# A change to a kernel

A Trainium2 kernel in raw Bass. Each change is traced through the code before it is run; then its result is given, and at the end why.

## The inputs

From the reference program:

~~~python
D_MODEL = 1024
BATCH = 1
SEQ = 256
DEPTH = 2
DEC_BATCH = 8
DEC_SEQ = 1
PAST_LEN = 1024
PAGE_SIZE = 128
BRANCH_W = D_MODEL // 2
HEAD_DIM = 64
ROPE_THETA = 500000.0
EPS = 1e-6
NEG = -1e30
FORCE = 1e9
Q_BLOCK = 128
HG_HEADS = 4
HG_K = BRANCH_W // HG_HEADS
HG_V = BRANCH_W // HG_HEADS
HG_CHUNK = 64
DSA_HEADS = BRANCH_W // HEAD_DIM
DSA_KV_HEADS = 2
IDX_HEADS = 8
IDX_DIM = 64
DSA_TOPK = 256
NSA_HEADS = BRANCH_W // HEAD_DIM
NSA_KV_HEADS = 2
CMP_BLOCK = 32
CMP_STRIDE = 16
CMP_HIDDEN = HEAD_DIM
SEL_BLOCK = 64
SEL_TOPN = 16
WINDOW = 512
DSA_KV_W = DSA_KV_HEADS * HEAD_DIM
NSA_KV_W = NSA_KV_HEADS * HEAD_DIM
IN_SPLITS = (
    HG_HEADS * HG_K, HG_HEADS * HG_K, HG_HEADS * HG_V, BRANCH_W,
    DSA_HEADS * HEAD_DIM, DSA_KV_W, DSA_KV_W, IDX_HEADS * IDX_DIM, IDX_DIM, IDX_HEADS, BRANCH_W,
    NSA_HEADS * HEAD_DIM, NSA_KV_W, NSA_KV_W, NSA_KV_W, NSA_KV_W, NSA_KV_W, NSA_KV_W, NSA_HEADS * 3, BRANCH_W,
    D_MODEL, D_MODEL, D_MODEL,
)
def setup_inputs(seed: int = 0) -> dict:
    key = jax.random.key(seed)
    ks = jax.random.split(key, 20)
    nrm = lambda k, shape, scale: scale * jax.random.normal(k, shape, jnp.float32)
    n_pages = PAST_LEN // PAGE_SIZE
    n_used = DEC_BATCH * n_pages
    n_phys = n_used + (n_used + 3) // 4
    page_table = jax.random.permutation(ks[2], n_phys)[:n_used].reshape(DEC_BATCH, n_pages).astype(jnp.int32)
    wc = min(WINDOW, PAST_LEN)
    return {
        'x_prompt': nrm(ks[0], (BATCH, SEQ, D_MODEL), 1.0),
        'x_sample': nrm(ks[1], (DEC_BATCH, DEC_SEQ, D_MODEL), 1.0),
        'cache_kv': nrm(ks[3], (DEPTH, n_phys, PAGE_SIZE, CACHE_W), 1.0),
        'page_table': page_table,
        'state_win': nrm(ks[4], (DEPTH, DEC_BATCH, wc, WIN_W), 1.0),
        'state_hgrn': nrm(ks[5], (DEPTH, DEC_BATCH, HG_HEADS, HG_K, HG_V), 0.3),
        'norm_g': 1.0 + nrm(ks[6], (DEPTH, D_MODEL), 0.02),
        'w_in': nrm(ks[7], (DEPTH, D_MODEL, IN_COLS), D_MODEL ** -0.5),
        'hgrn_lb_logits': nrm(ks[8], (DEPTH, HG_HEADS * HG_K), 0.5),
        'hgrn_onorm_g': 1.0 + nrm(ks[9], (DEPTH, HG_HEADS * HG_V), 0.02),
        'dsa_qk_norm_g': 1.0 + nrm(ks[10], (DEPTH, 2, HEAD_DIM), 0.02),
        'dsa_idx_k_norm_g': 1.0 + nrm(ks[11], (DEPTH, IDX_DIM), 0.02),
        'nsa_qk_norm_g': 1.0 + nrm(ks[12], (DEPTH, 4, HEAD_DIM), 0.02),
        'nsa_cmp_pe': nrm(ks[13], (DEPTH, 2, CMP_BLOCK, HEAD_DIM), 0.1),
        'nsa_cmp_w1': nrm(ks[14], (DEPTH, 2, CMP_BLOCK * HEAD_DIM, CMP_HIDDEN), (CMP_BLOCK * HEAD_DIM) ** -0.5),
        'nsa_cmp_b1': nrm(ks[15], (DEPTH, 2, CMP_HIDDEN), 0.01),
        'nsa_cmp_w2': nrm(ks[16], (DEPTH, 2, CMP_HIDDEN, HEAD_DIM), CMP_HIDDEN ** -0.5),
        'w_branch': nrm(ks[17], (DEPTH, 3, BRANCH_W, D_MODEL), BRANCH_W ** -0.5),
        'w_out': nrm(ks[18], (DEPTH, D_MODEL, D_MODEL), D_MODEL ** -0.5),
    }
def setup_inputs(seed=0):
    import zlib
    import numpy as np
    out = dict(_drawn_inputs(seed))
    spreads = {}
    factors = {'hgrn_onorm_g': 5.776,
     'dsa_qk_norm_g': 7.088,
     'dsa_idx_k_norm_g': 6.094,
     'nsa_qk_norm_g': 4.405,
     'nsa_cmp_pe': 5.228,
     'nsa_cmp_b1': 43.758}
    for name, (base, spread) in spreads.items():
        noise = np.random.default_rng([zlib.crc32(name.encode()), seed]).standard_normal(out[name].shape)
        drawn = base * np.exp(spread * noise) if base else spread * noise
        out[name] = jnp.asarray(drawn.astype(out[name].dtype))
    for name, factor in factors.items():
        out[name] = (out[name] * factor).astype(out[name].dtype)
    return out
~~~

## The kernel

This version passes the check below. Parts that the changes do not touch are left out, as marked.

~~~python
import numpy as np
import concourse.bass as bass
from concourse import mybir
from contextlib import ExitStack
F32 = mybir.dt.float32
I32 = mybir.dt.int32
ALU = mybir.AluOpType
ACT = mybir.ActivationFunctionType
AXX = mybir.AxisListType.X
D = 1024
LP = 256
NS = 8
LT = LP + NS
DEPTH = 2
PAST = 1024
# ... lines 16 to 18 left out
HD = 64
NH = 8
KD = D // 128
TOPK_P, TOPK_S = 64, 256
CB, CS = 32, 16
NCP = (LP - CB) // CS + 1
NCS = (PAST - CB) // CS + 1
SB = 64
NSEL = PAST // SB + 1
# ... lines 28 to 32 left out
ROWS = NS * NH
NU = NS * 4
ST = CS // 2
# ... lines 36 to 38 left out
NPAIR = NS // 2
# ... lines 40 to 76 left out
SQUARES = {GROUPS[n][0] + i: (b, i, n) for n, b in (("k", 0), ("dq", 1), ("nq", 0)) for i in range(GROUPS[n][1])}
# ... lines 78 to 98 left out
JOB_AT, LAST_JOB, NJOB = {}, {}, 0
# ... lines 100 to 219 left out
K_CMP, K_DSA, K_SEL, NKEY = 0, 2 * ST * 2 * NPB8, 2 * ST * 2 * NPB8 + PAGE, 2 * ST * 2 * NPB8 + 2 * PAGE
PAGE_PARTS = {"keys": (0, 128, NKEY), "vals": (128 * NKEY, 128, 256), "index": (128 * (NKEY + 256), HD, PAGE)}
NPAGE = 128 * (NKEY + 256) + HD * PAGE
def page_blocks(cache_kv):
    n = cache_kv.shape[1]
    cmp = cache_kv[..., 320:576].reshape(DEPTH, n, NPB8, ST, 2, 2, 2, HD)
    cmp = cmp.transpose(0, 1, 4, 7, 5, 3, 2, 6).reshape(DEPTH, n, 128, K_DSA)
# ... lines 227 to 239 left out
def hybrid_step(nc, x_cols, pages_kv, page_table, state_win, win_k, win_v, state_hgrn, weights, small_w, cmp_w1,
                const, gate_rows, y_cols, z_keys, z_vals, p_hgrn, s_win, s_hgrn):
    ctx = ExitStack()
    with ctx:
# ... lines 244 to 295 left out
        HVs, HK, od, dqk, FQ = at(11680, 128), at(11808, 128), at(11936, 128), at(12064, NS), at(12192, 4, ROWS)
# ... lines 297 to 313 left out
        S = at(14112, NS, 4, 128)
# ... lines 315 to 322 left out
        PT = (at(21280, 2, 512), at(16128, 2, 1024))
# ... lines 324 to 342 left out
        CV = at(25836, NS, 128)
        so = at(23312, 2, 512)
        o3 = at(26860, 4, 4, NS)
        PTc = at(26988, ROWS)
        sc4 = at(27052, 64)
        dr = at(27116, 64)
# ... lines 349 to 371 left out
        def K(name, rows=128):
            o, w = CONST[name]
            return cst[0:rows, o:o + w]
        ident, head_ones, ones = K("ident"), K("head_ones"), K("ones")
        lvl = K("levels").rearrange("p (l t) -> p l t", l=8).bitcast(I32)
        causal = K("causal")
        ps = ctx.enter_context(nc.psum_tensor("ps", [128, 8, 512], F32))
# ... lines 379 to 389 left out
            def mark(self, step):
                assert self.steps[self.done % len(self.steps)] == step, (step, self.steps, self.done)
                self.done += 1
                return 1
# ... lines 394 to 409 left out
        proj_ready, proj_free = sem("proj_ready"), sem("proj_free")
# ... lines 411 to 430 left out
        LV = list(range(9))
        hg_a = Steps("hg_a", ["gates", "ln"] + [f"e {i}" for i in LV] + ["far", "o", "kfT", "kd", "sfin", "od", "odT", "sq", "ln ss", "rs"])
        hg_v = Steps("hg_v", ["f", "d 0"] + sum([[f"d {i + 1}"] * (i < 8) + [f"m {i}"]
                     + ([f"a {i - 1}"] if i else ["a diag"]) * (i <= 7) for i in LV], []) + ["fq", "vd", "dqk", "sn 0", "sn 1"])
        hg_p = Steps("hg_p", ["a diag"] + [f"a {i}" for i in range(8)] + ["o", "kfT", "kd", "sfin", "qk", "od", "kv 0", "odT", "kv 1", "ss"])
# ... lines 436 to 451 left out
        dc_p = Steps("dc_p", ["w 0", "w 1", "w 2", "w 3", "new", "s cmp", "t cmp", "imp", "group imp", "PT", "oT"])
        dc_v = Steps("dc_v", [f"sum {p}" for p in range(NPAIR)] + ["s cmp", "n cmp", "imp", "drop", "masked", "new p", "scaled", "ev"])
        dc_a = Steps("dc_a", ["hb 0"] + sum([[f"hid {p}", f"c {p}", f"hb {p + 1}"] for p in range(NPAIR - 2)], [])
# ... lines 455 to 462 left out
        halves = (slice(0, HD), slice(HD, 128))
        HEADS = (0, 4, 1, 5, 2, 6, 3, 7)
        eight = [slice(32 * h, 32 * h + NS) for h in range(4)]
        all4 = slice(0, 96 + NS)
# ... lines 467 to 497 left out
        def page_numbers(engine, odd, seqs=range(NS)):
# ... lines 499 to 509 left out
        def load_keys(engine, l, u, odd, pages, sequences=(0, 1)):
# ... lines 511 to 529 left out
        def _(sp):
# ... lines 531 to 533 left out
            for l in range(DEPTH):
                l1 = bass.ds(l, 1)
                def send(name):
# ... lines 537 to 540 left out
                    if at_ >= NSLOT:
# ... lines 542 to 544 left out
                        elif old in SLAB_OF:
                            sp.wait_ge(proj_ready, l * NJOB + LAST_JOB[old])
# ... lines 547 to 629 left out
                sp.wait_ge(dc_p.sem, dc_p(l, "group imp"))
# ... lines 631 to 640 left out
        def _(pool):
# ... lines 642 to 646 left out
            for l in range(DEPTH):
# ... lines 648 to 660 left out
                pool.wait_ge(hg_a.sem, hg_a(l, "sfin"))
# ... lines 662 to 665 left out
                for u, h2 in enumerate(halves):
                    for kv, z in enumerate((Z_NCK, Z_NCV)):
                        for g, h in enumerate(halves):
# ... lines 669 to 711 left out
        def _(pe):
            mm = nc.tensor.matmul
            def keep_busy(bank, n):
                for _ in range(n):
                    mm(ps[:, bank, 0:LT], idle[:, 0:128], idle, start=True, stop=True)
# ... lines 717 to 723 left out
            for l in range(DEPTH):
                def project(name, only=None):
# ... lines 726 to 730 left out
                    for j, job in enumerate(jobs):
# ... lines 732 to 747 left out
                        pe.wait_ge(proj_free, l * NJOB + (n + 1))
# ... lines 749 to 754 left out
                        elif job[0] == "S":
                            heads = [slab_view(f"hi{i // 2}")[:, :, 128 * (i % 2):128 * (i % 2) + 128] for i in range(4)]
                            for k in range(KD):
                                for i in range(4):
                                    last = mm(ps[eight[i], n % 2, 0:128], hT[:, k, seq_cols], heads[i][:, k, :], start=(k == 0), stop=(k == KD - 1))
# ... lines 760 to 771 left out
                def seven(i):
# ... lines 773 to 780 left out
                    elif i == 1:
                        pe.wait_ge(proj_free, l * NJOB + JOB_AT["dkv", 1] + 1 + 2)
# ... lines 783 to 799 left out
                    elif i == 6:
                        pe.wait_ge(proj_free, l * NJOB + JOB_AT["nq1", 1] + 1 + 2)
# ... lines 802 to 813 left out
                def group(step):
# ... lines 815 to 826 left out
                for name in FRONT[1:]:
# ... lines 828 to 836 left out
                    else:
                        group(name)
                seven(6)
                group("ss nq")
# ... lines 841 to 845 left out
                for t in range(3):
                    n = 128 if t < 2 else NS
                    cols = slice(t * 128, t * 128 + n)
                    for i, z in enumerate((Z_DV, Z_NSV, Z_NWV)):
                        last = nc.tensor.transpose(ps[0:n, 2 + t, 128 * i:128 * i + 128], Z[:, z, cols], ident)
# ... lines 851 to 853 left out
                for t in range(2):
                    last = nc.tensor.transpose(ps[:, 2, t * NH:t * NH + NH], Z[0:NH, Z_IW, t * 128:t * 128 + 128], ident[0:NH, 0:NH])
                last.then_inc(pidx_p.sem, pidx_p.mark("iw"))
                def dots(n):
# ... lines 858 to 860 left out
                    r, j, bank = halves[h // 4], h % 4, 4 + n % 2
                    mm(ps[:, bank, 0:128], Z[r, Z_IQ + j, 0:128], Z[r, Z_IK, 0:128], start=True, stop=True)
                    mm(ps[:, bank, 128:384], Z[r, Z_IQ + j, 128:256], Z[r, Z_IK, 0:256], start=True, stop=True)\
                        .then_inc(pidx_p.sem, pidx_p.mark(f"dot {n}"))
                def key_scores(pair):
                    for i in range(2):
                        pe.wait_ge(ik_in[pair][i], (l + 1) * NPG * 16)
                    for i, h2 in enumerate(halves):
# ... lines 869 to 877 left out
                for h2 in halves:
# ... lines 879 to 898 left out
                last.then_inc(hg_p.sem, hg_p.mark("a diag"))
                project("hi1", 0)
                key_scores(3)
                def level_blocks(i):
                    if i < 5:
                        return [(h, h) for h in halves]
                    if i == 5:
                        return [(slice(r, r + 32), slice(r + 32, r + 64)) for r in (0, 64)]
                    return [(halves[0], halves[1])]
                def level(i):
# ... lines 909 to 915 left out
                            for h in range(4):
                                for s, q in level_blocks(i):
                                    x = m[:, h, t * 128 + s.start:t * 128 + s.stop]
                                    y = m[:, h, t * 128 + q.start:t * 128 + q.stop]
                                    last = mm(ps[s, b + t, h * 128 + q.start:h * 128 + q.stop], x, y, start=True, stop=True)
                    else:
                        for h in range(4):
                            last = mm(ps[:, 6, h * 128:h * 128 + 128], m[:, h, 0:128], m[:, h, 128:256], start=True, stop=True)
                    last.then_inc(hg_p.sem, hg_p.mark(f"a {i}"))
                level(0)
                project("hi1", 1)
                gates = iter(GATE_JOBS)
                mixes = iter(range(NMIX))
                def arrived(name):
# ... lines 930 to 942 stand in the diff
                    pe.wait_ge(mx_a.sem, mx_a(l, f"m {n}"))
                pe.wait_ge(sidx_a.sem, sidx_a(l, "relu"))
                for q in range(4):
                    h2 = halves[q // 2]
                    last = mm(ps[eight[q], 7, 0:NQ], iwS[h2], RI[h2, (q % 2) * NQ:(q % 2) * NQ + NQ], start=True, stop=True)
                last.then_inc(sidx_p.sem, sidx_p.mark("flat"))
                for i in range(1, 8):
                    level(i)
                    project(*next(gates))
                project(*next(gates))
                pe.wait_ge(hg_v.sem, hg_v(l, "a 6"))
                pe.wait_ge(sidx_v.sem, sidx_v(l, "flat"))
                pe.wait_ge(hg_a.sem, hg_a(l, "far"))
                pe.wait_ge(proj_free, l * NJOB + JOB_AT["hi1", 0] + 4)
# ... lines 957 to 961 left out
                last.then_inc(hg_p.sem, hg_p.mark("o"))
# ... lines 963 to 965 left out
                for t in range(2):
                    for h in range(4):
                        last = nc.tensor.transpose(ps[:, 2 + t, h * 128:h * 128 + 128], kf[:, h, t * 128:t * 128 + 128], ident)
                last.then_inc(hg_p.sem, hg_p.mark("kfT"))
                for h in range(4):
                    last = mm(ps[eight[h], 5, 0:128], kT[:, h, seq_cols], ident, start=True, stop=True)
                last.then_inc(hg_p.sem, hg_p.mark("kd"))
                project(*next(gates))
                pe.wait_ge(hg_a.sem, hg_a(l, "kfT"))
# ... lines 975 to 979 left out
                last.then_inc(hg_p.sem, hg_p.mark("sfin"))
                for h in range(4):
                    last = mm(ps[eight[h], 2, 0:NS], Zq[:, h, seq_cols], kT[:, h, seq_cols], start=True, stop=True)
                last.then_inc(hg_p.sem, hg_p.mark("qk"))
                project(*next(gates))
                pe.wait_ge(S_in, l * 16 + 16)
                pe.wait_ge(hg_v.sem, hg_v(l, "dqk"))
                pe.wait_ge(hg_a.sem, hg_a(l, "kd"))
                for s in range(NS):
                    for h in range(4):
                        mm(ps[eight[h], 5, 128:256], FQ[:, h, s * NS:(s + 1) * NS], S[:, s, h, :], start=(s == 0), stop=False)
                for h in range(4):
                    last = mm(ps[eight[h], 5, 128:256], dqk[eight[h], :], HVs[eight[h], :], start=False, stop=True)
                last.then_inc(hg_p.sem, hg_p.mark("od"))
                def outer(i):
                    for h in range(4):
                        last = mm(ps[:, (2, 3, 6, 7)[h], :], HK[eight[h], :], VD[eight[h], 4 * i:4 * i + 4, :], start=True, stop=True)
# ... lines 997 to 1005 stand in the diff
                for i in range(3):
                    last = mm(ps[:, (4, 5, 0)[i], 0:352], ones, HSQ[:, i * 352:(i + 1) * 352], start=True, stop=True)
                last.then_inc(hg_p.sem, hg_p.mark("ss"))
                def scores(a, t):
                    _, zq, zk = attn[a]
                    for j in range(4):
                        for g, r in enumerate(halves):
                            q = Z[r, zq + j, t * 128:t * 128 + 128]
                            if t == 0:
                                last = mm(ps[:, g, j * 128:j * 128 + 128], q, Z[r, zk, 0:128], start=True, stop=True)
                            else:
                                last = mm(ps[:, 2 + 2 * g + j // 2, (j % 2) * 256:(j % 2) * 256 + 256], q, Z[r, zk, 0:256], start=True, stop=True)
                    last.then_inc(at_p.sem, at_p.mark(f"s {a}{t}"))
                mixed(0)
                project(*next(gates))
                pe.wait_ge(hg_a.sem, hg_a(l, "ln ss"))
                pe.wait_ge(proj_free, l * NJOB + NJOB + 2)
# ... lines 1023 to 1025 left out
                mix(6)
                mix(7)
                mix(6, after=1)
                for a in range(3):
                    for t in range(2):
                        for g in range(2):
                            pe.wait_ge(at_v.sem, at_v(l, f"n {a}{t}{g}"))
                            if a and t == 0:
                                mixed(2 + 2 * a)
                            x = SX[t][:, g, :].rearrange("p (j s) -> p j s", j=4)
                            for kb in range(t + 1):
                                for j in range(4):
                                    last = nc.tensor.transpose(ps[:, (g, 2 + 2 * g + kb)[t], j * 128:j * 128 + 128], x[:, j, kb * 128:kb * 128 + 128], ident)
                            last.then_inc(at_p.sem, at_p.mark(f"t {a}{t}{g}"))
                    for t in range(2):
# ... lines 1041 to 1045 left out
                        mixed(3 + 2 * a)
                        for kb in range(t + 1):
                            for g, r in enumerate(halves):
                                last = mm(ps[r, 6 + t, :], values(a, kb)[:, r], PT[t][:, g, kb * 512:kb * 512 + 512], start=(kb == 0), stop=(kb == t))
                        last.then_inc(at_p.sem, at_p.mark(f"o {a}{t}"))
                    if a < 2:
                        pe.wait_ge(at_v.sem, at_v(l, f"s {a + 1}01"))
                        mix(0)
                        pe.wait_ge(at_v.sem, at_v(l, f"ev {a}0"))
                        mix(6)
# ... lines 1056 to 1066 left out
                mix(3)
# ... lines 1068 to 1071 left out
                mix(2, after=8)
                pe.wait_ge(cp_a.sem, cp_a(l, "out"))
                for t in range(2):
                    for h in (0, 4, 1, 5, 2, 6, 3, 7):
                        r, j = halves[h // 4], h % 4
                        last = mm(ps[:, 4 + 2 * (h // 4) + t, j * NCP:j * NCP + NCP], Z[r, Z_NQ + j, t * 128:t * 128 + 128], ckP[r, 0:NCP], start=True, stop=True)
                last.then_inc(cp_p.sem, cp_p.mark("s"))
                mix(3, after=9)
                pe.wait_ge(cp_v.sem, cp_v(l, "s"))
                mix(4)
                mixed(11)
                pe.wait_ge(cp_v.sem, cp_v(l, "n"))
                for t in range(2):
                    for h in range(NH):
                        last = nc.tensor.transpose(ps[0:NCP, h // 2, (h % 2) * 256 + t * 128:(h % 2) * 256 + t * 128 + 128], SC[:, t, h, :], ident)
                last.then_inc(cp_p.sem, cp_p.mark("t"))
                mix(7)
                pe.wait_ge(cp_a.sem, cp_a(l, "t"))
                for t in range(2):
                    for g, r in enumerate(halves):
                        if g == t:
                            mixed(12 + t)
# ... lines 1094 to 1097 left out
                for c in range(3):
# ... lines 1099 to 1104 left out
                    if c == 0:
                        pe.wait_ge(cp_a.sem, cp_a(l, "ev 7"))
                        mix(7)
                    elif c == 1:
                        pe.wait_ge(cp_v.sem, cp_v(l, "ev"))
                        mix(6)
                    else:
                        mix(7, after=14)
# ... lines 1113 to 1124 left out
                def compress(u):
                    p, hf = u // 2, u % 2
                    if hf == 0 and p >= 2:
                        pe.wait_ge(dc_a.sem, dc_a(l, f"c {p - 2}"))
# ... lines 1129 to 1136 left out
                def compressed(p):
                    pe.wait_ge(dc_a.sem, dc_a(l, f"hid {p}"))
                    b = 6 + p % 2
                    mm(ps[:, b, 0:2 * NCS], w2[:, 0, :], hid[:, 0, :, :], start=True, stop=True)
                    for e in range(2):
                        last = mm(ps[0:NCS, b, 128 + 128 * e:256 + 128 * e], hid[:, 1, e, :], w2[:, 1, :], start=True, stop=True)
                    last.then_inc(dc_p.sem, dc_p.mark(f"w {p}"))
                for u in range(NUNIT):
                    for i in range(2):
                        pe.wait_ge(page_in[u % 4][i], (l * 2 + u // 4 + 1) * 64)
                    if u == 0:
                        pe.wait_ge(cp_v.sem, cp_v(l, "gb 2"))
                        mixed(15)
                    if u == 2:
                        mixed(16)
# ... lines 1152 to 1157 left out
                for a, (h, c) in enumerate(((halves[0], 0), (halves[1], 0), (halves[0], NS))):
                    mm(ps[h, 5, c:c + NS], QF[:, 1 + min(a, 1), :], kn[:, a, :], start=True, stop=True)
                pe.wait_ge(dc_a.sem, dc_a(l, "c 2"))
                mix(6)
                compressed(NPAIR - 1)
                pe.wait_ge(sidx_v.sem, sidx_v(l, "left out"))
                mm(ps[0:ROWS, 5, 32:33], K("seq_rows")[eight[3]], dropped[eight[3], NQ:NQ + 1], start=True, stop=True)
                pe.wait_ge(dc_a.sem, dc_a(l, "scores"))
                for q in range(4):
                    last = mm(ps[0:ROWS, (0, 1, 2, 4)[q], 0:NQ], K("seq_rows")[eight[q]], dropped[eight[q], 0:NQ], start=True, stop=True)
                last.then_inc(dc_p.sem, dc_p.mark("new"))
                pe.wait_ge(dc_a.sem, dc_a(l, f"c {NPAIR - 1}"))
                for p in range(NPAIR):
                    for e in range(2):
                        last = mm(ps[quarter[e], 3, 0:NCS], queries_of(1, p + NPAIR * e), ckd[:, p + NPAIR * e, :], start=(p == 0), stop=(p == NPAIR - 1))
                last.then_inc(dc_p.sem, dc_p.mark("s cmp"))
# ... lines 1174 to 1189 stand in the diff
                for i in range(4):
                    nc.tensor.transpose(ps[:, 4, i * ROWS:(i + 1) * ROWS], SW[0:ROWS, i * 128:i * 128 + 128], ident[0:ROWS, 0:ROWS])
                nc.tensor.transpose(ps[0:NS, 4, 256:384], dr[:, 24:24 + NS], ident)
                nc.tensor.transpose(ps[0:NS, 4, 384:448], dr[0:ROWS, 32:32 + NS], ident[0:ROWS, 0:ROWS]).then_inc(dc_p.sem, dc_p.mark("PT"))
                mix(3)
                pe.wait_ge(dc_a.sem, dc_a(l, "PT"))
                for a in range(3):
                    for b in range(NS):
                        mm(ps[eight[b % 4], 4 * (b // 4) + a, 0:128], pn8[:, a * ROWS + b * NH:a * ROWS + (b + 1) * NH], vn[:, a, :],
                           start=True, stop=False)
                pe.wait_ge(v_in[0], (l + 1) * NS * 4 * 16)
                pe.wait_ge(v_in[1], (l + 1) * NS * 5 * 16)
                for k in (1, 0):
                    for i in range(NPG):
                        for a in range(2):
                            for q in range(4):
                                b = 4 * k + q
                                mm(ps[eight[q], 4 * k + a, 0:128], PTd[:, 2 * i + a, b * NH:(b + 1) * NH], V[:, b, i, a, :],
                                   start=False, stop=i == NPG - 1)
                    for i in range(4):
                        for q in range(4):
                            b = 4 * k + q
                            last = mm(ps[eight[q], 4 * k + 2, 0:128], PTd[:, 2 * NPG + i, b * NH:(b + 1) * NH], Vw[:, b, i, :], start=False, stop=i == 3)
                    last.then_inc(dx_p.sem, dx_p.mark(f"x {k}"))
                    mix(3, after=22 - k)
                pe.wait_ge(dc_v.sem, dc_v(l, "scaled"))
                for k in range(2):
                    for a in range(4):
                        last = nc.tensor.transpose(ps[:, 6 + k, a * 128:a * 128 + 96 + NH], so[all4, k, a * 128:a * 128 + 128], ident[all4, all4])
                last.then_inc(dc_p.sem, dc_p.mark("oT"))
                for a in range(3):
                    if a == 1:
                        pe.wait_ge(dc_v.sem, dc_v(l, "ev"))
                    for i in range(2):
                        v = arrived(f"b{a}{i}")
                        for dd in range(4):
                            d = 4 * i + dd
                            if a == 0 and d == 3:
                                mixed(23)
# ... lines 1229 to 1246 left out
        IW_SCALE = NH ** -0.5 * HD ** -0.5
        taken = float(np.float32(TAKEN))
        @block.scalar
        def _(act):
# ... lines 1251 to 1256 left out
            act.sem_inc(proj_free, 2)
            small_loads(nc.scalar, 0)
            act.wait_ge(init_done, 2)
            for l in range(DEPTH):
# ... lines 1261 to 1271 left out
                act.sem_inc(proj_free, 4)
# ... lines 1273 to 1275 left out
                def evacuate(name, only=None):
                    for j, job in enumerate(SLAB_OF[name][2]):
# ... lines 1278 to 1280 left out
                        act.wait_ge(proj_ready, l * NJOB + (n + 1))
                        src = ps[0:min(job[3], 128), n % 2, 0:LT]
                        if job[0] == "F":
                            copy(fT[:, job[1], :], src).then_inc(proj_free, 1)
                            continue
                        if job[0] == "S":
                            for i in range(4):
                                last = copy(HVs[eight[i], :], ps[eight[i], n % 2, 0:128])
                            last.then_inc(proj_free, 1)
                            continue
                        if name == "ikw":
                            b, i, _ = SQUARES[Z_IK]
                            for h in halves:
                                copy(Z[h, Z_IK, :], ps[0:HD, n % 2, 0:LT])
                                A(SQ[b][h, i, :], ps[0:HD, n % 2, 0:LT], ACT.Square)
                            copy(Z[0:56, Z_IW, :], ps[HD:120, n % 2, 0:LT]).then_inc(proj_free, 1)
                            continue
                        if job[0] == "Y":
                            copy(Y[:, job[1] // 4, job[1] % 4, :], src).then_inc(proj_free, 1)
                            continue
                        if job[1] in SQUARES and job[0] == "T":
                            b, i, group = SQUARES[job[1]]
                            copy(Z[:, job[1], :], src)
                            A(SQ[b][:, i, :], src, ACT.Square).then_inc(proj_free, 1)
                            if job[1] == (Z_NWK if group == "k" else GROUPS[group][0] + 3):
                                act.drain().then_inc(grp_a.sem, grp_a.mark(f"sq {group}"))
                            continue
                        if job[0] == "T":
                            A(Z[0:job[3], job[1], :], src, ACT.Silu if name[:2] == "hq" else ACT.Copy).then_inc(proj_free, 1)
                            continue
                        w, o = job[3], job[4]
                        copy(HV[:, :, o:o + w], ps[:, n % 2, :].rearrange("p (t c) -> p t c", t=2)[:, :, 0:w]).then_inc(proj_free, 1)
                def squares(i):
                    act.wait_ge(sv_v.sem, sv_v(l, f"c {i}"))
                    for job in SLAB_OF[SEVEN[i]][2]:
                        if job[1] in SQUARES:
                            b, c, group = SQUARES[job[1]]
                            A(SQ[b][:, c, :], Z[:, job[1], :], ACT.Square)
                            if job[1] == (Z_NWK if group == "k" else GROUPS[group][0] + 3):
                                act.drain().then_inc(grp_a.sem, grp_a.mark(f"sq {group}"))
# ... lines 1321 to 1350 left out
                copy(iwP, ps[:, 2, 0:2 * NH].rearrange("p (t h) -> p t h", t=2), IW_SCALE).then_inc(pidx_a.sem, pidx_a.mark("iw"))
# ... lines 1352 to 1368 left out
                act.drain().then_inc(hg_a.sem, hg_a.mark("gates"))
                act.wait_ge(hg_v.sem, hg_v(l, "f"))
                A(D_, fT[:, :, 0:LP], ACT.Ln).then_inc(hg_a.sem, hg_a.mark("ln"))
                evacuate("hi0")
                DE = (E_, D_)
                for i in range(2):
                    act.wait_ge(hg_v.sem, hg_v(l, f"d {i}"))
                    A(DE[i], DE[i], ACT.Exp).then_inc(hg_a.sem, hg_a.mark(f"e {i}"))
# ... lines 1377 to 1382 left out
                def take(bank, func=ACT.Copy):
                    n = next(mixes)
                    act.wait_ge(mx_p.sem, mx_p(l, f"m {n}"))
                    if n == 0:
                        act.wait_ge(rows_out, l * 32 + 32)
                    A(mix_at[n], ps[:, bank, 0:LT], func).then_inc(mx_a.sem, mx_a.mark(f"m {n}"))
                for i in range(2, 9):
                    act.wait_ge(hg_v.sem, hg_v(l, f"d {i}"))
                    A(DE[i % 2], DE[i % 2], ACT.Exp).then_inc(hg_a.sem, hg_a.mark(f"e {i}"))
                    evacuate(*next(gates))
                act.wait_ge(hg_p.sem, hg_p(l, "a 7"))
                copy(AT[:, 2, :, :], ps[:, 6, :].rearrange("p (h t) -> p h t", h=4)).then_inc(hg_a.sem, hg_a.mark("far"))
                evacuate(*next(gates))
                act.wait_ge(hg_p.sem, hg_p(l, "o"))
                for t in range(2):
                    last = copy(HO[:, :, t * 128:t * 128 + 128], ps[:, 6 + t, :].rearrange("p (h t) -> p h t", h=4))
                last.then_inc(hg_a.sem, hg_a.mark("o"))
                evacuate(*next(gates))
                act.wait_ge(hg_p.sem, hg_p(l, "kfT"))
                copy(M_[:, 1, :].rearrange("p (b c) -> p b c", b=2), ps[:, 2:4, :]).then_inc(hg_a.sem, hg_a.mark("kfT"))
                act.wait_ge(hg_p.sem, hg_p(l, "kd"))
                copy(HK[all4], ps[all4, 5, 0:128]).then_inc(hg_a.sem, hg_a.mark("kd"))
                evacuate(*next(gates))
                act.wait_ge(hg_p.sem, hg_p(l, "sfin"))
                copy(cb[:, :, 0:128], ps[:, 4, :].rearrange("p (h v) -> p h v", h=4)).then_inc(hg_a.sem, hg_a.mark("sfin"))
# ... lines 1408 to 1410 left out
                act.wait_ge(hg_p.sem, hg_p(l, "od"))
                copy(od[all4], ps[all4, 5, 128:256]).then_inc(hg_a.sem, hg_a.mark("od"))
                act.wait_ge(hg_p.sem, hg_p(l, "odT"))
                copy(HO[:, :, seq_cols], ps[:, 4, 0:128].rearrange("p (h s) -> p h s", h=4)[:, :, 0:NS]).then_inc(hg_a.sem, hg_a.mark("odT"))
                act.drain()
                A(HSQ, HO.rearrange("p h t -> p (h t)"), ACT.Square).then_inc(hg_a.sem, hg_a.mark("sq"))
                A(spare[:, :], epsb[:, :], ACT.Ln)
                take(1)
                act.wait_ge(hg_p.sem, hg_p(l, "ss"))
                hsq = HSQ.rearrange("p (i c) -> p i c", i=3)
                A(hsq[:, 0:2, :], ps[:, 4:6, 0:352], ACT.Ln, scale=1.0 / 128, bias=epsb[:, :])
                A(hsq[:, 2, :], ps[:, 0, 0:352], ACT.Ln, scale=1.0 / 128, bias=epsb[:, :]).then_inc(hg_a.sem, hg_a.mark("ln ss"))
                act.drain()
                A(HSQ, HSQ, ACT.Exp, scale=-0.5).then_inc(hg_a.sem, hg_a.mark("rs"))
                evacuate(*next(gates))
                def exps(a):
                    for t, g in GH:
# ... lines 1428 to 1433 left out
                        if a == 0 and (t, g) != (0, 0):
                            take((6, 7, 6)[2 * t + g - 1])
                        if a and t:
                            take((0, 6)[g])
# ... lines 1438 to 1459 left out
                take(2)
# ... lines 1461 to 1463 left out
                take(3)
                take(2)
# ... lines 1466 to 1470 left out
                take(3)
                take(4)
                act.wait_ge(cp_p.sem, cp_p(l, "t"))
                copy(PTC[0:NCP].rearrange("p h t -> p (h t)").rearrange("p (b c) -> p b c", b=4), ps[0:NCP, 0:4, :]).then_inc(cp_a.sem, cp_a.mark("t"))
                take(7)
                act.wait_ge(cp_p.sem, cp_p(l, "o"))
                for g in (1, 0):
                    r, b = halves[g], 5 + 2 * g
                    copy(OC[r, 0, :, 128:256], ps[r, b, :].rearrange("p (j t) -> p j t", j=4)).then_inc(cp_a.sem, cp_a.mark(f"ev {b}"))
                for c in range(3):
                    take((7, 6, 7)[c])
                def pair_blocks(p, rows):
                    return ps[rows, 6 + p % 2, :].rearrange("p (x n g) -> p x n g", x=4, g=2)
                def shift(p):
                    act.wait_ge(pg_p.sem, pg_p(l, f"u {2 * p + 1}"))
                    lo, hi = halves
                    copy(hb[lo], pair_blocks(p, hi)[:, :, 1:, 0])
                    copy(hb[hi], pair_blocks(p, lo)[:, :, 0:NCS, 1]).then_inc(dc_a.sem, dc_a.mark(f"hb {p}"))
                def hidden(p):
                    act.wait_ge(dc_v.sem, dc_v(l, f"sum {p}"))
# ... lines 1491 to 1493 left out
                    last.then_inc(dc_a.sem, dc_a.mark(f"hid {p}"))
                def take_compressed(p):
                    act.wait_ge(dc_p.sem, dc_p(l, f"w {p}"))
                    copy(ckd.rearrange("p (e q) n -> p q e n", e=2)[:, p], ps[:, 6 + p % 2, 0:2 * NCS].rearrange("p (e n) -> p e n", e=2))
                    copy(CV[0:NCS].rearrange("p (e q) n -> p q e n", e=2)[:, p], ps[0:NCS, 6 + p % 2, 128:384].rearrange("p (e n) -> p e n", e=2))\
                        .then_inc(dc_a.sem, dc_a.mark(f"c {p}"))
# ... lines 1500 to 1503 left out
                    take_compressed(p)
                shift(NPAIR - 1)
                copy(SS[:, 0:PAST].rearrange("p (b c) -> p b c", b=2), ps[:, 0:2, :], SCALE)
                for th in range(2):
                    copy(SW[0:ROWS, 256 * th:256 * th + 256], ps[halves[th], 2, 0:256], SCALE)
                act.drain().then_inc(dc_a.sem, dc_a.mark("scores"))
                hidden(NPAIR - 1)
                take(6)
                take_compressed(NPAIR - 1)
                act.wait_ge(dc_v.sem, dc_v(l, "s cmp"))
                A(sc4[0:ROWS, 0:NCS], sc4[0:ROWS, 0:NCS], ACT.Exp, bias=st[0:ROWS, 40:41], accum_out=sa[0:ROWS, 40:41])
                act.drain().then_inc(dc_a.sem, dc_a.mark("e cmp"))
                A(SW[0:ROWS, 0:WIN + 1], SW[0:ROWS, 0:WIN + 1], ACT.Exp, bias=st[0:ROWS, 44:45], accum_out=sa[0:ROWS, 44:45])
                act.drain().then_inc(dc_a.sem, dc_a.mark("e w"))
# ... lines 1518 to 1524 stand in the diff
                take(5)
                act.wait_ge(dc_p.sem, dc_p(l, "PT"))
                for i in range(2):
                    copy(PTd[:, 8 * i:8 * i + 8, :].rearrange("p i r -> p (i r)"), ps[:, 2 + 4 * i, :])
                copy(PTd[:, 16:20, :].rearrange("p i r -> p (i r)"), ps[:, 4, 0:256])
                copy(pn8, ps[0:NS, 4, 256:448])
                act.drain().then_inc(dc_a.sem, dc_a.mark("PT"))
                take(3)
                take(3, ACT.Sigmoid)
                act.drain()
                for a in range(3):
                    if a == 0:
                        act.wait_ge(back_in, l * 16 + 16)
# ... lines 1538 to 1540 left out
                take(3, ACT.Sigmoid)
        @block.vector
        def _(ve):
# ... lines 1544 to 1587 left out
            for l in range(DEPTH):
                def scaled(n):
                    name, j = ("iq0", "iq1")[n // 2], n % 2
                    ve.wait_ge(proj_ready, l * NJOB + (n + 1))
# ... lines 1592 to 1706 left out
                for g, h in enumerate(halves):
# ... lines 1708 to 1713 left out
                i8 = ident[0:NS, 0:NH]
                TT(iwD, Z[0:NH, Z_IW, seq_cols].unsqueeze(2).to_broadcast([NH, NS, NH]), i8.unsqueeze(1).to_broadcast([NH, NS, NH]), ALU.mult)\
# ... lines 1716 to 1719 left out
                for u, h2 in enumerate(halves):
                    for g, h in enumerate(halves):
                        TC(qi[h2, :, u * NH + 4 * g:u * NH + 4 * g + 4], Z[h, Z_IQ:Z_IQ + 4, LP + u:LT:2].rearrange("p j a -> p a j"))
                ve.wait_ge(sidx_p.sem, sidx_p(l, "iwb"))
                STT(iwS, ps[:, 6, 0:NS], IW_SCALE, K("own_s"), ALU.mult, ALU.mult)
                ve.drain().then_inc(sidx_v.sem, sidx_v.mark("iws"))
                for n, h in enumerate(HEADS):
# ... lines 1727 to 1733 left out
                    if n == 5:
                        rotation("nq", 4)
                        ve.drain()
                        for g, h2 in enumerate(halves):
# ... lines 1738 to 1741 left out
                        for a in range(2):
                            TC(QC[:, a, :].rearrange("p (b x) -> p b x", b=NS)[:, :, 0:NH], qf[:, 1 + a, :, :])
# ... lines 1744 to 1752 left out
                TT(i2, i2, K("seq_rows", NS), ALU.mult)
                ve.drain()
                ve.memset(scores_in[0:96, NQ:NQ + 1], taken)
                RED(scores_in[eight[3], NQ:NQ + 1], i2, AXX, ALU.add)
                ve.drain().then_inc(sidx_v.sem, sidx_v.mark("new"))
                ve.wait_ge(hg_a.sem, hg_a(l, "gates"))
# ... lines 1759 to 1763 left out
                ve.wait_ge(hg_a.sem, hg_a(l, "ln"))
                for h in range(4):
                    nc.vector.tensor_tensor_scan(cb[:, h, :], K("chunk_reset"), D_[:, h, :], 0.0, ALU.mult, ALU.add)
# ... lines 1767 to 1802 left out
                def merge(i, banks, level):
                    ve.wait_ge(hg_p.sem, hg_p(l, "a diag" if i < 0 else f"a {i}"))
# ... lines 1805 to 1807 left out
                    elif i < 6:
                        areas = [(h, h) for h in halves]
                    else:
                        areas = [halves]
# ... lines 1812 to 1817 left out
                def left_out(rounds):
                    for n in rounds:
                        x = unsorted if n else scores_in
                        nc.vector.max(sorted_[all4, 8 * n:8 * n + 8], x[all4])
                        ve.drain()
                        if n < TOPK_S // 8 - 1:
                            nc.vector.match_replace(unsorted[all4], sorted_[all4, 8 * n:8 * n + 8], x[all4], taken)
                            ve.drain()
                def best_of_pairs():
                    for a in (0, 2):
                        TC(pairs_[eight[a]], sorted_[eight[a + 1]])
                    ve.drain()
                    for a, best in ((0, ALU.max), (2, ALU.min)):
                        STT(sorted_[eight[a]], pairs_[eight[a]], -1.0, sorted_[eight[a]], ALU.mult, best)
# ... lines 1832 to 1891 left out
                for i in range(9):
                    if i < 8:
                        decays(i + 1)
                    ve.wait_ge(hg_a.sem, hg_a(l, f"e {i}"))
# ... lines 1896 to 1916 left out
                TT(VD[all4], HVs[all4].unsqueeze(1).to_broadcast([96 + NS, NS, 128]),
                   K("own_32")[all4].unsqueeze(2).to_broadcast([96 + NS, NS, 128]), ALU.mult).then_inc(hg_v.sem, hg_v.mark("vd"))
# ... lines 1919 to 1926 left out
                ve.wait_ge(hg_p.sem, hg_p(l, "qk"))
                TT(dqk[all4], ps[all4, 2, 0:NS], K("own_32")[all4], ALU.mult).then_inc(hg_v.sem, hg_v.mark("dqk"))
                left_out(range(0, 4))
                ve.wait_ge(S_in, l * 16 + 16)
                for i in range(2):
                    ve.wait_ge(hg_p.sem, hg_p(l, f"kv {i}"))
# ... lines 1933 to 1964 left out
                ve.wait_ge(hg_a.sem, hg_a(l, "rs"))
# ... lines 1966 to 2027 left out
                def join(p):
                    ve.wait_ge(dc_a.sem, dc_a(l, f"hb {p}"))
# ... lines 2030 to 2032 left out
                    TT(hs[hi], x[hi][:, :, 1:, 1], hb[hi], ALU.add).then_inc(dc_v.sem, dc_v.mark(f"sum {p}"))
# ... lines 2034 to 2049 left out
                ve.wait_ge(dc_a.sem, dc_a(l, "scores"))
                ve.wait_ge(dc_p.sem, dc_p(l, "new"))
# ... lines 2052 to 2069 left out
                ve.wait_ge(dc_p.sem, dc_p(l, "s cmp"))
# ... lines 2071 to 2073 left out
                RED(c40, c4, AXX, ALU.max, negate=True).then_inc(dc_v.sem, dc_v.mark("s cmp"))
                ve.wait_ge(dc_a.sem, dc_a(l, "e cmp"))
                nc.vector.reciprocal(c40, sa[0:ROWS, 40:41])
                ve.drain()
                TS(c4, c4, c40, None, ALU.mult).then_inc(dc_v.sem, dc_v.mark("n cmp"))
                ve.wait_ge(dc_a.sem, dc_a(l, "e w"))
# ... lines 2080 to 2085 left out
                ve.wait_ge(dc_p.sem, dc_p(l, "imp"))
                d17 = dr[lo, 0:NSEL]
                TC(d17, ps[lo, 3, 0:NSEL]).then_inc(dc_v.sem, dc_v.mark("imp"))
                ve.wait_ge(dc_p.sem, dc_p(l, "group imp"))
# ... lines 2090 to 2100 left out
                ve.drain().then_inc(dc_v.sem, dc_v.mark("drop"))
# ... lines 2102 to 2105 left out
                ve.drain().then_inc(dc_v.sem, dc_v.mark("masked"))
                ve.wait_ge(dc_a.sem, dc_a(l, "e"))
# ... lines 2108 to 2112 left out
                ve.drain().then_inc(dc_v.sem, dc_v.mark("new p"))
# ... lines 2114 to 2118 left out
                ve.drain().then_inc(dc_v.sem, dc_v.mark("scaled"))
                ve.wait_ge(dc_p.sem, dc_p(l, "oT"))
# ... lines 2121 to 2132 left out
                ve.drain().then_inc(dc_v.sem, dc_v.mark("ev"))
# ... lines 2134 to 2203 left out
~~~

## The check

Each version is built for the chip and then run in the instruction-level simulator with its race detector on. The run must end, and the outputs must be finite and agree with the reference within bounds. A version can fail by a data race, a semaphore race, a deadlock, NaN or inf, wrong values, a read of memory that it has not written, or a refusal by the build. The simulator fills memory that was never written with NaN and refuses most reads of bytes that still belong to an earlier tile. The race detector takes semaphore waits and drains, with what follows from them, as order. Queue order serves between TensorE's matmuls and transposes, except in the row-tile case below; on another engine it does not order a compute instruction's write after an earlier compute instruction's read, whatever the distance. It also counts as data races, when nothing orders them, two engines on one PSUM bank and 32-partition quadrant, reads included; two matmuls from different row tiles of one tiling mode into one bank and quadrant; and two Pool instructions in which different Q7 cores both read or both write the same 16 partitions, the cores being counted from each operand's start partition. A wait on an engine's compute instruction covers its earlier compute instructions. Most reads of SBUF or PSUM bytes last written under another tensor's name are refused, padding included.

## Change 1, to the kernel above

~~~diff
--- before.py
+++ after.py
@@ -930,13 +930,15 @@
                     slot, use, dmas = SLOT_AT[name]
                     pe.wait_ge(slab_in[slot], (l * SLOT_DMAS[slot] + dmas) * 16)
                     return slab_view(name)
-                def mix(bank, after=None):
+                def mix(bank, after=None, between=None):
                     n = next(mixes)
                     if after is not None:
                         pe.wait_ge(mx_a.sem, mx_a(l, f"m {after}"))
                     a, d = n // KD, n % KD
                     v = arrived(f"m{a}{d // 2}")
                     for k in range(KD):
+                        if between and k == 2:
+                            between()
                         last = mm(ps[:, bank, 0:LT], v[:, k, (d % 2) * 128:(d % 2) * 128 + 128], hT[:, k, :], start=(k == 0), stop=(k == KD - 1))
                     last.then_inc(mx_p.sem, mx_p.mark(f"m {n}"))
                 def mixed(n):
@@ -997,9 +999,10 @@
                     last.then_inc(hg_p.sem, hg_p.mark(f"kv {i}"))
                 pe.wait_ge(hg_v.sem, hg_v(l, "vd"))
                 outer(0)
-                pe.wait_ge(hg_a.sem, hg_a(l, "od"))
-                nc.tensor.transpose(ps[:, 4, all4], od[all4], ident[all4, all4]).then_inc(hg_p.sem, hg_p.mark("odT"))
-                mix(1)
+                def seq_outputs():
+                    pe.wait_ge(hg_a.sem, hg_a(l, "od"))
+                    nc.tensor.transpose(ps[:, 4, all4], od[all4], ident[all4, all4]).then_inc(hg_p.sem, hg_p.mark("odT"))
+                mix(1, between=seq_outputs)
                 pe.wait_ge(hg_v.sem, hg_v(l, "sn 0"))
                 outer(1)
                 pe.wait_ge(hg_a.sem, hg_a(l, "sq"))
@@ -1174,16 +1177,17 @@
                 mix(6, after=17)
                 pe.wait_ge(dc_v.sem, dc_v(l, "n cmp"))
                 nc.tensor.transpose(ps[0:NCS, 4, 0:ROWS], sc4[0:ROWS, 0:NCS], ident[0:ROWS, 0:ROWS]).then_inc(dc_p.sem, dc_p.mark("t cmp"))
-                pe.wait_ge(dc_a.sem, dc_a(l, "t cmp"))
-                mm(ps[halves[1], 3, 0:NSEL], PTc[0:NCS, :], K("cover", NCS), start=True, stop=True).then_inc(dc_p.sem, dc_p.mark("imp"))
-                for b in range(NS):
-                    mm(ps[eight[b % 4], 7, b // 4 * 128:b // 4 * 128 + 128], PTc[0:NCS, b * NH:(b + 1) * NH], CV[0:NCS, b, :], start=True, stop=True)
-                pe.wait_ge(dc_v.sem, dc_v(l, "imp"))
-                mm(ps[halves[1], 3, 0:NSEL], K("group_sum")[halves[1], :], dr[halves[1], 0:NSEL], start=True, stop=True)\
-                    .then_inc(dc_p.sem, dc_p.mark("group imp"))
-                mix(6, after=18)
+                def block_scores():
+                    pe.wait_ge(dc_a.sem, dc_a(l, "t cmp"))
+                    mm(ps[halves[1], 3, 0:NSEL], PTc[0:NCS, :], K("cover", NCS), start=True, stop=True).then_inc(dc_p.sem, dc_p.mark("imp"))
+                    for b in range(NS):
+                        mm(ps[eight[b % 4], 7, b // 4 * 128:b // 4 * 128 + 128], PTc[0:NCS, b * NH:(b + 1) * NH], CV[0:NCS, b, :], start=True, stop=True)
+                    pe.wait_ge(dc_v.sem, dc_v(l, "imp"))
+                    mm(ps[halves[1], 3, 0:NSEL], K("group_sum")[halves[1], :], dr[halves[1], 0:NSEL], start=True, stop=True)\
+                        .then_inc(dc_p.sem, dc_p.mark("group imp"))
+                mix(0, between=block_scores)
                 mix(5)
-                mixed(19)
+                mixed(18)
                 pe.wait_ge(dc_v.sem, dc_v(l, "new p"))
                 for i in range(8):
                     nc.tensor.transpose(ps[:, 2 + 4 * (i // 4), (i % 4) * 128:(i % 4) * 128 + 128], SS[:, i * 128:i * 128 + 128], ident)
@@ -1518,7 +1522,7 @@
                 take(6)
                 act.wait_ge(dc_p.sem, dc_p(l, "t cmp"))
                 copy(PTc[0:NCS, :], ps[0:NCS, 4, 0:ROWS]).then_inc(dc_a.sem, dc_a.mark("t cmp"))
-                take(6)
+                take(0)
                 act.wait_ge(dc_v.sem, dc_v(l, "masked"))
                 A(SS[:, 0:PAST + 1], SS[:, 0:PAST + 1], ACT.Exp, bias=st[:, 43:44], accum_out=sa[:, 43:44])
                 act.drain().then_inc(dc_a.sem, dc_a.mark("e"))
~~~

### Trace

1. The diff, hunk by hunk.
   - `mix` gains `between`, which is called before the k == 2 matmul.
   - First user: `mix(1, between=seq_outputs)`. The wait on hg_a "od" and the bank 4 transpose "odT" move inside the bank 1 group, so k = 0 and k = 1 now precede that wait.
   - Second user: `mix(0, between=block_scores)` replaces `mix(6, after=18)`. The imp work (bank 3, bank 7) moves inside it, and `mixed(19)` becomes `mixed(18)`.
   - ACT: the matching `take(6)` becomes `take(0)`.

2. Are the interrupted accumulation groups sound? The k = 0 matmul starts the bank 1 group and k = 7 ends it. The transpose goes to bank 4. The Trainium skill's PSUM page says a starting matmul clears written-bits only over its own bank and quadrants, so bank 1 keeps its partial sum. In the second use the group is in bank 0 and the inserted matmuls write banks 3 and 7. This closes.

3. Do the step marks keep their order? hg_p expects "od", "kv 0", "odT", "kv 1". `outer(0)` marks kv 0, then seq_outputs marks odT, then `outer(1)` marks kv 1. For dc_p, "t cmp", "imp", "group imp", "PT" also stays in order. No assertion fires.

4. Mix numbers in the second site. The old `mix(6, after=18)` reused bank 6, so the preceding `mix(6, after=17)` is n = 18. The new bank 0 mix is n = 19 and `mix(5)` is n = 20. ACT does take(6) for 18, the t cmp copy, take(0) for 19, and later take(5) for 20. Banks and numbers match.

5. Is bank 0 free for mix 19? ACT copied the SS scores from banks 0 and 1 before "scores". PE then wrote bank 0 for "new". The vector engine waits on "new" well before its "s cmp" and "n cmp" marks. PE waits for "n cmp" before this mix, which covers vector reads standing in that earlier stretch. Bank 0 closes there.

6. Banks after it. The eight transposes write banks 2 and 6, and bank 6 last held mix 18, so `mixed(18)` is the right wait. Bank 0 is next written by the `pn8` matmuls. They follow the wait on dc_a "PT", and ACT does take(0) and take(5) before PT. Both close.

7. Could the second site deadlock? block_scores waits for ACT's "t cmp", which needs only take 18 and the t cmp transpose, both already issued. Its second wait needs vector "imp", fed by the imp matmul before it. SP has a wait on "group imp", so could the weights of mix 19 sit behind it? n = 19 gives a = 2, d = 3, slab m21. n = 18 gives d = 2, also m21, already arrived. No cycle.

8. Could the first site deadlock? ACT's "od" needs hg_p "od", already marked. The ACT take of mix 0 comes after odT and sq, and PE issues odT without waiting for that take. Slab m00 is now awaited before odT. Its send lines are left out, and nothing printed ties them to odT.

9. Who last used bank 1 before `mix(1)`? Call the gate projections G0, G1 and so on. Y is stored as `job[1] // 4, job[1] % 4`, and three gates of BRANCH_W = 512 columns give 3 × 4 = 12 tiles. Each engine prints 7 + 4 = 11 calls, so each has one in an omitted stretch. ACT evacuates seven in the loop, G7 after "far", G8 after "o", G9 after "kd", and one after "rs". The remaining one fits only lines 1408 to 1410 between "sfin" and "od", if placed as G10. On PE, G9 follows hg_p "kd", G10 follows "qk", and G11 follows `mixed(0)`.

10. Which parity is G11? The "ss" matmuls write banks 4, 5 and 0. G11 is projected after them and before PE waits for "ln ss", while ACT still has to read bank 0. Only bank 1 is compatible with the passing kernel, and `mixed(0)` just before G11 protects that bank from mix 0. So G11 is bank 1, G10 bank 0, G9 bank 1.

11. What orders ACT's read of G9 in bank 1 before the new k = 0 matmul of `mix(1)`? Candidates on PE:
   - Projecting G10, which is job NJOB − 2, waits for `l * NJOB + NJOB - 1`. With the initial 2 this means NJOB − 3 evacuations in the layer, jobs 0 to NJOB − 4, ending at G8. G9 is NJOB − 3 and is not covered.
   - hg_a "kd" is marked by the HK copy, and ACT evacuates G9 after it. Not covered.
   - hg_v "dqk" follows the vector engine's wait for hg_p "qk", and "vd" comes before it. Neither shows a wait on G9's evacuation.
   - `S_in` and slab m00 are DMA arrivals; the wait ahead of `S_in` and the send call of m00 are left out.
   - hg_a "od" did cover it: ACT marks od after the G9 evacuation and the sfin copy. It formerly stood before all of `mix(1)`.

12. Run the new order. PE issues outer(0), passes the slab wait and calls mm on `ps[:, 1, 0:LT]` for k = 0, all four quadrants. ACT may still be at `copy(Y[...], src)` with src = `ps[..., 1, 0:LT]` for G9. The od wait arrives only before k = 2. `mix` was called with after = None, so it has no wait of its own on bank 1. ACT can be late: after "kd" it owes G9, sfin and more, while PE's od matmuls need none of these. This is a write after read, and a bank shared by two engines, which the Trainium skill's PSUM page says needs a semaphore.

13. The transpose in bank 4 itself keeps the od wait, which covers ACT's sfin copy from bank 4. That one is closed.

14. Weighing. The second site holds. The first starts a bank 1 group ahead of the only printed wait covering ACT's last read of bank 1. Some hidden DMA gating could supply the order, and the G9 placement rests on a count of 12 gates. The forecast is a data race on PSUM bank 1 between ACT's G9 evacuation and the first matmuls of mix 0.

Verdict before the run: it fails with a data race (chance of passing: 24 in 100).

### Result

The version failed with a data race.

~~~text
PsumBankConflict: PSUM bank conflict (core 0): PE WRITE(ps) and the earlier Activation READ(ps) both use PSUM bank 1, partitions 0-31, and nothing orders them: the earlier instruction is Activation instruction #95 and engine PE is only synchronized with Activation instructions through #94.
Prior Instruction I-7226 : ACT Activation wait:S[proj_ready]>=28 out=[dt.float32@Y_set+2376:[[3168, 128], [1, 264]]] in=[dt.float32@ps_set+512:[[4096, 128], [1, 264]], 0, 1, 0] func=ActivationFunctionType.Copy  update:S[proj_free]++1
Current Instruction I-3822 :  PE Matmult wait:S[slab_in2]>=128 out=[dt.float32@ps_set+512:[[4096, 128], [1, 264]]] in=[dt.float32@hT_set:[[2112, 128], [1, 264]], dt.float32@slab_set+4096:[[6144, 128], [1, 128]]] start_tensor_calc=True stop_tensor_calc=False tile_size=(128, 128) tile_position=(0, 0) 
~~~

## Trying a fix

Step 11 found this: Activation #95, waiting on proj_ready 28, is G9's read of bank 1; Y offset 2376 = 9 × 264 confirms tile 9. PE's "kd" wait plausibly ends at #94. Waiting for "sfin" covers #95 while k = 0 and k = 1 still precede "od".

~~~diff
--- before.py
+++ after.py
@@ -1003,4 +1003,5 @@
                     pe.wait_ge(hg_a.sem, hg_a(l, "od"))
                     nc.tensor.transpose(ps[:, 4, all4], od[all4], ident[all4, all4]).then_inc(hg_p.sem, hg_p.mark("odT"))
+                pe.wait_ge(hg_a.sem, hg_a(l, "sfin"))
                 mix(1, between=seq_outputs)
                 pe.wait_ge(hg_v.sem, hg_v(l, "sn 0"))
~~~

ACT marks "sfin" after evacuating G9, so the wait orders that read before the bank 1 group. PE marked hg_p "sfin" earlier, so no cycle appears. Lines 1408 to 1410 likely read only bank 0. At the second site, "n cmp" and "t cmp" protect bank 0 and the later reuse. A second fault hidden behind the early stop is the remaining risk, but a pass is likely. Chance of passing: 89 in 100.

The patched version passed the check.

The run confirms the added order; the patched version was not run on a chip. It cures the race. The "sfin" wait also takes in ACT's bank 4 copy, which bank 1 does not need, and gives up the overlap of k = 0 and k = 1 with that copy. A `proj_free` wait ending at G9's evacuation would be narrower, but it was not run. In the try, "t cmp" does not order the later reuse of bank 0, because ACT marks it before `take(0)`; the wait on dc_a "PT" does, as step 6 found. The forecast guessed at lines 1408 to 1410, and neither use of `between` was run alone.

## Why change 1 failed

Two engines that use one PSUM bank and quadrant need an order between them, reads included; the check and the Trainium skill's PSUM page both say so. Before the change, the "od" wait stood ahead of all of `mix(1)` and supplied that order. By that page a chip can be harmed too: if the two accesses coincide, an error is raised and the reader may get wrong data.

The trace in hindsight. The forecast was right, by the true cause. Steps 11 and 12 decided it, and both hold. Steps 9 and 10 rested on a count of 12 gates and on left-out lines for one call on each engine; the message bears out their placement of G9 in bank 1. It also settles step 14's doubt: the slab wait, `slab_in2>=128`, supplies no order with Activation #95. Step 5 leaned on unseen vector reads of bank 0, and step 8 on unseen slab sends. The patched version keeps the second site unchanged, which supports the closings of steps 4 to 7 in the simulator.

To carry over. When a wait moves behind matmuls that it stood ahead of, check which earlier reads and writes by other engines in the PSUM bank and quadrants of those matmuls it was covering, and count what the remaining semaphore waits reach.
